# A change to a kernel

A Trainium2 kernel in raw Bass. Each change is traced through the code before it is run; then its result is given, and at the end why.

## The inputs

From the reference program:

~~~python
D_MODEL = 1024
BATCH = 1
SEQ = 512
DEPTH = 1
CHUNK = 64
Q_BLOCK = 128
DA_HEADS = 4
DA_HEAD_DIM = 64
DA_WIDTH = DA_HEADS * 2 * DA_HEAD_DIM
SB_HEADS = 8
SB_HEAD_DIM = 64
SB_WIDTH = SB_HEADS * SB_HEAD_DIM
MIX_WIDTH = DA_WIDTH + SB_WIDTH
IN_WIDTH = 3 * DA_WIDTH + 3 * SB_WIDTH
REL_BUCKETS = 32
REL_MAX_DIST = 128
N_GROUPS = 4
EXPERTS_PER_GROUP = 8
N_EXPERTS = N_GROUPS * EXPERTS_PER_GROUP
TOP_K = 2
EXPERT_HIDDEN = 512
MOE_BLOCK = 256
EPS = 1e-6
CTX_LEN = 256
GRID_W = 64
FOURIER_GROUPS = 4
FOURIER_GROUP_DIM = 128
FOURIER_WIDTH = FOURIER_GROUPS * FOURIER_GROUP_DIM
MLA_HEADS = 8
QK_NOPE_DIM = 64
QK_ROPE_DIM = 32
V_HEAD_DIM = 64
Q_LORA_RANK = 256
KV_LORA_RANK = 128
MIX_WIDTH_2 = FOURIER_WIDTH + MLA_HEADS * V_HEAD_DIM
KV_COL = FOURIER_WIDTH + Q_LORA_RANK
IN_WIDTH_2 = FOURIER_WIDTH + Q_LORA_RANK + KV_LORA_RANK + QK_ROPE_DIM
D_FF = -(-8 * D_MODEL // (3 * 256)) * 256
ROPE_BASE = 10000.0
NORM_EPS = 1e-6
_drawn_inputs = setup_inputs
def setup_inputs(seed=0):
    out = dict(first_inputs(seed))
    for name, value in second_inputs(seed + 1).items():
        if name != "x":
            out[name + "_2"] = value
    return out
def setup_inputs(seed=0):
    import zlib
    import numpy as np
    out = dict(_drawn_inputs(seed))
    spreads = {}
    factors = {'qn_g': 2.677,
     'kn_g': 3.153,
     'lam_q1': 62.068,
     'sb_out_g': 2.824,
     'b_router_g': 53.608,
     'b_router_e': 6.544,
     'ctx_2': 3.155,
     'g_q_a_2': 8.0,
     'g_kv_a_2': 2.978,
     'lam_k2': 2.77,
     'subln_g': 4.071,
     'g_ffn': 2.86,
     'b_ada_2': 3.83,
     'g_post_mix_2': 4.877,
     'g_pre_ffn_2': 3.261,
     'g_post_ffn_2': 4.54}
    for name, (base, spread) in spreads.items():
        noise = np.random.default_rng([zlib.crc32(name.encode()), seed]).standard_normal(out[name].shape)
        drawn = base * np.exp(spread * noise) if base else spread * noise
        out[name] = __import__('jax').numpy.asarray(drawn.astype(out[name].dtype))
    for name, factor in factors.items():
        out[name] = (out[name] * factor).astype(out[name].dtype)
    return out
~~~

## The kernel

This version passes the check below. Parts that the changes do not touch are left out, as marked.

~~~python
from contextlib import ExitStack
import numpy as np
import concourse.bass as bass
from concourse import mybir
F32 = mybir.dt.float32
F32R = mybir.dt.float32r
SBUF_BYTES = 229376
I32 = mybir.dt.int32
ALU = mybir.AluOpType
ACT = mybir.ActivationFunctionType
AX = mybir.AxisListType.X
EPS = 1e-6
# ... lines 13 to 20 left out
N_PARAM = 927
C_ID, C_BLK, C_ONE, C_NTRI, C_NONE, C_STRI, C_REV, C_IOTA, C_IE, C_THR, C_PERM, C_I99, C_THH, C_FOLD, C_END = (
    0, 128, 256, 384, 512, 640, 768, 896, 1024, 1056, 1064, 1192, 1200, 1208, 1272)
class Steps:
    def __init__(self, e, sem):
        self.e, self.sem, self.n = e, sem, 0
    def __call__(self, ins):
        self.n += 1
        ins.then_inc(self.sem, 1)
        self.e.wait_ge(self.sem, self.n)
# ... lines 31 to 36 left out
def mm(e, o, l, r, first, last):
    return e.matmul(o, l, r, start=first, stop=last, skip_group_check=True)
def acc(e, o, pairs):
    for k, (l, r) in enumerate(pairs):
# ... lines 41 to 46 left out
def program(nc, I, out):
    ctx = ExitStack()
    with ctx:
        body(nc, ctx, I, out)
def body(nc, ctx, I, out):
    base, end = {}, [-(-(SBUF_BYTES - nc.sbuf_bytes_remaining) // 32) * 32]
    def sb(name, shape, dt=F32):
# ... lines 54 to 56 left out
        return nc.alloc_sbuf_tensor_at(name, shape, dt, offset=base[name])
    def again(name, shape, on, at=0):
        return nc.alloc_sbuf_tensor_at(name, shape, F32R, offset=base[on] + 4 * at)
    def sem(name):
        return ctx.enter_context(nc.semaphore(name))
    ring = sb("ring", [128, NSLOT, SLOT])
    X = sb("X", [128, 4, 1024])
# ... lines 64 to 67 left out
    TMP = sb("TMP", [128, 4096])
    CST = sb("CST", [128, C_END])
    PRM = sb("PRM", [128, N_PARAM + 320])
# ... lines 71 to 74 left out
    P = [ps[:, b, :] for b in range(8)]
# ... lines 76 to 83 left out
    rev = CST[:, C_REV:C_REV + 128]
    iota = CST[:, C_IOTA:C_IOTA + 128]
    iexp = CST[:, C_IE:C_IE + 32]
    thr, thh = CST[:, C_THR:C_THR + 7], CST[:, C_THH:C_THH + 7]
    i99 = CST[:, C_I99:C_I99 + 8]
    perm = CST[:, C_PERM:C_PERM + 128]
    fold, fold_t = (CST[:, C_FOLD + 32 * k:C_FOLD + 32 * k + 32] for k in range(2))
    at = [0]
    def prm(n):
        at[0] += n
        assert at[0] <= N_PARAM + 320
        return PRM[:, at[0] - n:at[0]]
    g_attn, g_ffn, g_pre, g_pref, g_post, g_postf = (prm(8) for _ in range(6))
    qg, kg, sbg, slg, kvg = (prm(1) for _ in range(5))
    qag = prm(2)
    bada = prm(48)
    cc = prm(16).rearrange("p (k r) -> p k r", r=2)
    lam = prm(256)
    brt = prm(36)
    WR = prm(512).rearrange("p (c n) -> p c n", c=8)
    RB = prm(4)[0:32, :]
    assert at[0] == N_PARAM
    MOD = prm(96).rearrange("p (k r) -> p k r", r=2)
    Am = prm(16).rearrange("p (k r) -> p k r", r=2)
    Af = prm(8)
    GPm, GPf = prm(8), prm(8)
    ss, rs = prm(4), prm(4)
    sso, rso = prm(16), prm(16)
    nlam = prm(1)
    lt = prm(4)
    mx, nm, zz, rz = (prm(6) for _ in range(4))
    gate = prm(8).rearrange("p (j t) -> p j t", j=2)
    S = prm(8).rearrange("p (j t) -> p j t", j=2)
    small = prm(64)
# ... lines 118 to 124 stand in the diff
    HH, HL = (again(n, [128, 8, 512], o) for n, o in (("HH", "B23"), ("HL", "TO")))
    dq, dk, sq, sk = (B3[:, 2048 * m:2048 * m + 2048].rearrange("p (m n) -> p m n", m=4) for m in range(4))
    dv = B1[:, 0:2048].rearrange("p (t n) -> p t n", t=4)
    sv = B1[:, 2048:4096].rearrange("p (t n) -> p t n", t=4)
    QX = ring[:, 4, :].rearrange("p (s m n) -> p s m n", s=2, m=4)
    dq1, sq1 = QX[:, 0], QX[:, 1]
    UH, UL = ([again(f"{n}{k}", [128, 1024], "ring", SLOT * 3 + 2048 * k + a) for k in range(2)] for n, a in (("UH", 0), ("UL", 1024)))
    NORM = [[TMP[:, 1024 + 1024 * k + 512 * j:1536 + 1024 * k + 512 * j] for j in range(2)] for k in range(2)]
    TB = TO[:, 0:2048].rearrange("p (h n) -> p h n", h=4)
    OD = TO[:, 2048:4096].rearrange("p (t n) -> p t n", t=4)
    lj = LW[:, 256:320]
    CS = LW[:, 0:256].rearrange("p (k r) -> p k r", r=32)
    ce = small[:, 0:16].rearrange("p (k r) -> p k r", r=2)
    AD = [B2[:, 2048 + 512 * g:2560 + 512 * g] for g in range(3)]
    E = [[TMP[:, 1024 * k + 512 * j:1024 * k + 512 * j + 512] for j in range(2)] for k in range(3)]
    WT = [TMP[:, 3072 + 512 * k:3584 + 512 * k] for k in range(2)]
    DA = [(qt, h) for qt in (3, 2, 1, 0) for h in range(4)]
    oT = B2.rearrange("p (c n) -> p c n", c=8)
    LP = [TMP[:, 1280 * k:1280 * k + 1280] for k in range(2)]
    AE = [TMP[:, 2560:3840], B2[:, 0:1280], ring[:, 3, 2560:3840]]
    LH = [again("LH0", [128, 1280], "ring", SLOT * 3), again("LH1", [128, 1280], "B1")]
    LL = [again("LL0", [128, 1280], "ring", SLOT * 3 + 1280), again("LL1", [128, 1280], "TO", 512)]
    TRI = again("TRI", [128, 256], "ring", SLOT * 3 + 3840)
    ntr, nor = TRI[:, 0:128], TRI[:, 128:256]
    off = [0, 512, 896, 1152]
    grp = [(0, 512), (512, 896), (896, 1280)]
    blocks = [[0], [1], [2, 3]]
    odv = TO[:, 2048:4096].rearrange("p (g n) -> p g n", n=128)
    jk = LW[:, 256:384]
    OH_, OL_ = (again(n, [128, 8, 512], "B23", 4096 + 4096 * k) for k, n in enumerate(("OH", "OL")))
    VH, VL = ([again(f"{n}{k}", [128, 1024], "B1", 2048 * k + a) for k in range(2)] for n, a in (("VH", 0), ("VL", 1024)))
    WO_BANKS = [[0, 1, 2, 3], [6, 7, 4, 5]]
    h2T = B3[:, 0:4096].rearrange("p (c n) -> p c n", c=8)
    LT = TMP[:, 3584:4096]
# ... lines 159 to 161 left out
    SL = TMP[0:64, 0:512]
    HG = [TMP[0:64, 512 + 512 * k:1024 + 512 * k] for k in range(2)]
    HT = [TMP[:, 1536 + 256 * k:1792 + 256 * k].rearrange("p (f n) -> p f n", f=4) for k in range(2)]
    YS = [TMP[:, 2048 + 512 * k:2560 + 512 * k] for k in range(2)]
# ... lines 166 to 170 left out
    def tmp(*shape):
        n = int(np.prod(shape))
        w = TMP[:, dat[0]:dat[0] + n]
# ... lines 174 to 187 left out
    OX = [TMP[:, 256 * j:256 * j + 256].rearrange("p (t n) -> p t n", t=4) for j in range(2)]
    XX = TMP[:, 512:1024].rearrange("p (c n) -> p c n", c=8)
    SX, HX, YX = TMP[0:64, 1024:1536], TMP[0:64, 1536:2048], TMP[:, 2304:2816]
    TX = TMP[:, 2048:2304].rearrange("p (f n) -> p f n", f=4)
# ... lines 192 to 196 left out
    jc = TMP[:, 0:1024]
    hT = B1[:, :].rearrange("p (c n) -> p c n", c=8)
    DR = [B2[:, 128 * k:128 * k + 128] for k in range(4)]
    FT = B3[:, 0:1281]
# ... lines 201 to 206 left out
    RC, RSn = TMP[:, 3072:3584], TMP[:, 3584:4096]
    qa = TO[:, 0:1024].rearrange("p (m n) -> p m n", m=2)
    QSQ, qden = [TMP[:, 0:512], TMP[:, 512:1024]], TMP[:, 0:512]
# ... lines 210 to 215 left out
    xr, ur = TMP[:, 0:512], TMP[:, 512:1024]
    gpm = TO[:, 0:1024]
    gpf = TMP[:, 3072:4096]
    DG = [B2[:, 2048 + 512 * n:2560 + 512 * n] for n in range(4)]
    UT = [TMP[:, 0:512], TMP[:, 2048:2560]]
    UO = [TMP[:, 2560:2816], TMP[:, 2816:3072]]
    AG, FS = [TMP[:, 512:1024], TMP[:, 1024:1536]], TMP[:, 1536:2048]
    AM = [B3[0:1, 1408:1536], B3[0:1, 1536:1664]]
    PT = [B[:, 0:3072].rearrange("p (k n) -> p k n", k=6) for B in (B1, B3)]
    E2 = [TMP[:, 768 * k:768 * k + 768] for k in range(3)]
    sc = 96.0 ** -0.5
    yt = TMP[:, 1024:2048]
    XH, XL = (again(n, [128, 8, 512], "ring", SLOT * k) for n, k in (("XH", 3), ("XL", 4)))
    WH = [again(f"WH{k}", [128, 2048], o, 0) for k, o in enumerate(("B1", "TO"))]
    WL = [again(f"WL{k}", [128, 2048], o, 2048) for k, o in enumerate(("B1", "TO"))]
    xn3 = B3[:, 4096:8192].rearrange("p (t n) -> p t n", t=4)
    HF = [TMP[:, 2048 + 256 * k:2304 + 256 * k] for k in range(4)]
    aT = B23[:, 0:11264].rearrange("p (f n) -> p f n", f=22)
    SG = [TMP[:, 2048 + 512 * k:2560 + 512 * k] for k in range(2)]
    items = [I["w_in"][m] for m in range(6)]
    I_ADA = len(items)
    items += [I["w_ada_2"][b] for b in range(12)]
    I_WO = len(items)
    items += [I["w_o"][h] for h in range(2)]
    I_EXP = len(items)
    for x in range(NE):
        items += [I["w1"][x], I["w3"][x], I["w2"][x]]
    I_IN2 = len(items)
    items += [I["w_in_2"][:, 0:3328], I["w_b_2"], I["w_in_2"][:, 3328:7424]]
    I_OUT = len(items)
    items += [I["w_out_2"][h] for h in range(2)]
    I_GU = len(items)
    items += [I["w_gu_2"][b] for b in range(11)]
    I_DN = len(items)
    items += [I["w_down_2"][:, 4096 * b:min(4096 * b + 4096, 22528)] for b in range(6)]
    where, before, landed = [], [], []
    line_up, count = [0, 1, 2], [0] * (NSLOT + 3)
    for i in range(len(items)):
        line_up = {I_EXP + 1: [3, 4], I_EXP + 5: [NSLOT + 2, NSLOT + 1, NSLOT]}.get(i, []) + line_up
        if i == I_IN2:
            line_up = [k for k in line_up if k < 3]
        if i == I_EXP + 57:
            line_up.remove(NSLOT + 2)
        k = line_up.pop(0)
        line_up.append(k)
        before.append(max([j for j in range(i) if where[j] == k], default=None))
        where.append(k)
        count[k] += 16
        landed.append(count[k])
    last_in_TO = max(j for j in range(len(items)) if where[j] == NSLOT + 2)
    def slot_at(i, lo, hi):
        k = where[i]
        return ring[:, k, lo:hi] if k < NSLOT else (B3[:, 0:4096], B3[:, 4096:8192], TO)[k - NSLOT][:, lo:hi]
    def slot(i, n, cols, at=0):
        return slot_at(i, at, at + n * cols).rearrange("p (c n) -> p c n", c=n)
    i1, iw, i0 = I_IN2, I_IN2 + 1, I_IN2 + 2
    W1, W0 = slot(i1, 8, 416), slot(i0, 8, 512)
    WQ = slot(iw, 2, 768)
    WKV = slot_at(iw, 1536, 2560)
    WF, FC = slot_at(iw, 2560, 3072), slot_at(iw, 3072, 3328)
    wv = WKV[:, 512:1024]
    WO2 = [slot(I_OUT + h, 8, 512) for h in range(2)]
    slot_in = [sem(f"slot{k}_in") for k in range(NSLOT + 3)]
# ... lines 279 to 284 stand in the diff
        sem(n) for n in ("xT_mm", "hT_hi", "hT_lo", "proj_hi", "proj_lo", "proj_mm"))
    dn_act, dn_mm, dqk_out, dv_out, sq_out, sk_out, sv_out = (
        sem(n) for n in ("dn_act", "dn_mm", "dqk_out", "dv_out", "sq_out", "sk_out", "sv_out"))
    tb_mm, tb_cp, lam_dot, lam_exp, lam_set, cs_exp, cs_set = (
        sem(n) for n in ("tb_mm", "tb_cp", "lam_dot", "lam_exp", "lam_set", "cs_exp", "cs_set"))
    da_s, da_max, da_exp, da_w, da_T, da_wt, da_o, od_out = (
        sem(n) for n in ("da_s", "da_max", "da_exp", "da_w", "da_T", "da_wt", "da_o", "od_out"))
    ada_mm, ada_row, ada_T, ada_mod, mod_set = (sem(n) for n in ("ada_mm", "ada_row", "ada_T", "ada_mod", "mod_set"))
    tri_set, sb_z, sb_log, sb_relu, sb_lsel, sb_split, sb_s, sb_exp, sb_asel, sb_o, sb_oT = (
        sem(n) for n in ("tri_set", "sb_z", "sb_log", "sb_relu", "sb_lsel", "sb_split", "sb_s", "sb_exp", "sb_asel", "sb_o", "sb_oT"))
    sbn_act, sbn_mm, sbn_out, od_sq, od_rs, od_nrm, od_T, od_hi, od_lo, so_hi, so_lo = (
        sem(n) for n in ("sbn_act", "sbn_mm", "sbn_out", "od_sq", "od_rs", "od_nrm", "od_T", "od_hi", "od_lo", "so_hi", "so_lo"))
    wo_hi, wo_lo, wo_mm, x1 = (sem(n) for n in ("wo_hi", "wo_lo", "wo_mm", "x1"))
    h2_sq, h2_rs, h2_T, h2c_act, h2c_dve, h2n, lg_mm, lg_cp, lg_T, rt_step, ms_set, rank_mm, s0_set = (
        sem(n) for n in ("h2_sq", "h2_rs", "h2_T", "h2c_act", "h2c_dve", "h2n", "lg_mm", "lg_cp", "lg_T", "rt_step", "ms_set", "rank_mm", "s0_set"))
    eg_sub, e2_sub, eg_exp, gate_set, si_set = (sem(n) for n in ("eg_sub", "e2_sub", "eg_exp", "gate_set", "si_set"))
    oh_set, ga_mm, ga_xt, up_mm, up_sl, up_hg, hg_T, ht_cp, dn_mm2, ys_cp = (
        sem(n) for n in ("oh_set", "ga_mm", "ga_xt", "up_mm", "up_sl", "up_hg", "hg_T", "ht_cp", "down_mm", "ys_cp"))
    y_out = [sem("y0_out"), sem("y1_out")]
    cleared = sem("cleared")
    ctx_in, cr_act, cr_dve, cT_mm, cT_dve = (sem(n) for n in ("ctx_in", "cr_act", "cr_dve", "cT_mm", "cT_dve"))
# ... lines 306 to 312 stand in the diff
                    sb_asel, sb_oT, sbn_act, sbn_mm, sbn_out, od_sq, od_rs, od_nrm, od_T, od_hi, od_lo, so_hi, so_lo, wo_hi, x1,
                    sb_o, wo_lo, wo_mm, h2_sq, h2_rs, h2_T, h2c_act, h2c_dve, lg_mm, lg_cp, lg_T]
    again_ = iter(spent)
    gb_in = [next(again_) for n in range(8)]
    ft_in, rope_in, out_done = (next(again_) for n in ("ft_in", "rope_in", "out_done"))
    xo, xo_act, xo_T, hT_dve, hT_act = (next(again_) for n in ("xo", "xo_act", "xo_T", "hT_dve", "hT_act"))
    qa_mm, qa_act, qa_dve, qn_mm, kv_mm, kr_act, kvn_act, kvn_mm, kvn_dve = (
        next(again_) for n in ("qa_mm", "qa_act", "qa_dve", "qn_mm", "kv_mm", "kr_act", "kvn_act", "kvn_mm", "kvn_dve"))
    qr_mm, q_dve, q_act, kr_mm, kr_dve, pos_mm, pos_act, pos_dve, tu_mm, tu_dve = (
        next(again_) for n in ("qr_mm", "q_dve", "q_act", "kr_mm", "kr_dve", "pos_mm", "pos_act", "pos_dve", "tu_mm", "tu_dve"))
    v_mm, v_act, k_mm, k_dve, k_act, kr_pool = (next(again_) for n in ("v_mm", "v_act", "k_mm", "k_dve", "k_act", "kr_pool"))
    dg_set, sp_mm, sp_cp, cw_mm, cw_cp, fi_mm, fi_cp, eo_set, fc_mm, fc_cp, ft_mm, ft_cp, fo_cp = (
        next(again_) for n in ("dg_set", "sp_mm", "sp_cp", "cw_mm", "cw_cp", "fi_mm", "fi_cp", "eo_set", "fc_mm", "fc_cp", "ft_mm", "ft_cp", "fo_cp"))
    ml_s, ml_max, ml_e, ml_n, ml_T, ml_pt, ml_o, ml_cat = (
        next(again_) for n in ("ml_s", "ml_max", "ml_e", "ml_n", "ml_T", "ml_pt", "ml_o", "ml_cat"))
    wout_mm, gm_act, gm_dve, x3_act, x3n = (next(again_) for n in ("wout_mm", "gm_act", "gm_dve", "x3_act", "x3n"))
    h3_T, h3_act, h3_dve, h3_hi, h3_lo = (next(again_) for n in ("h3_T", "h3_act", "h3_dve", "h3_hi", "h3_lo"))
    ws_hi, ws_lo, gu_mm, sg_act, at_dve, as_hi, as_lo, down_mm, gf_act, gf_dve = (
        next(again_) for n in ("ws_hi", "ws_lo", "gu_mm", "sg_act", "at_dve", "as_hi", "as_lo", "ffn_down_mm", "gf_act", "gf_dve"))
    def consumed(j):
        if j < I_ADA:
            return proj_lo, 4 * j + 4
        if j < I_WO:
            return ada_mm, j - I_ADA + 1
        if j < I_EXP:
            return wo_lo, 4 * (j - I_WO) + 4
        if j < I_IN2:
            return (dn_mm2 if (j - I_EXP) % 3 == 2 else up_mm), (j - I_EXP) // 3 + 1
        if j < I_OUT:
            return (kv_mm, 2) if j == i1 else (k_mm, 4) if j == iw else (fi_mm, 4)
        if j < I_GU:
            return wout_mm, 8
        if j < I_DN:
            return ws_lo, 2 * (j - I_GU) + 2
        return ws_lo, 22 + 2 * (j - I_DN) + 2
    def passes(step):
        def go(e):
            n = e.alloc_register("passes")
            e.reg_load(n, SMI[0:1, 8:9])
            with e.If_ne(n, 0):
                with e.Fori(0, e.snap(n, min_val=1, max_val=NOVF)):
                    step(e)
        return go
    def sp_pass(e):
        for s in (go_dve, go_pe, go_act):
            e.sem_inc(s, 1)
        e.wait_ge(ov_dve, 1)
        x = e.value_load(icell[:, 0:1], min_val=0, max_val=NE - 1)
        y = e.value_load(icell[:, 1:2], min_val=NE * CAP, max_val=(NTILE - 1) * CAP)
        e.dma_start(WX[0], I["w1"][bass.ds(x, 1)].rearrange("e p n -> p (e n)")).then_inc(ov_w1, 16)
        e.dma_start(WX[1], I["w3"][bass.ds(x, 1)].rearrange("e p n -> p (e n)")).then_inc(ov_w3, 16)
        e.dma_start(WX[2], I["w2"][bass.ds(x, 1)].rearrange("e p n -> p (e n)")).then_inc(ov_w2, 16)
        e.wait_ge(ov_act, 2)
        for h in range(2):
            e.dma_start(ydram[bass.ds(y, CAP), 512 * h:512 * h + 512], YX[64 * h:64 * h + 64, :]).then_inc(ov_y, 16)
        e.wait_ge(ov_y, 32)
        for s in (ov_dve, ov_pe, ov_act, ov_w1, ov_w3, ov_w2, ov_y):
            e.sem_clear(s)
    def sync(e):
        def load(i):
# ... lines 373 to 385 stand in the diff
            e.wait_ge(*consumed(before[i]))
            load(i)
        e.wait_ge(sb_o, 4)
        load(I_EXP + 1)
        load(I_EXP + 2)
        for i in range(I_EXP + 3, I_EXP + 5):
            e.wait_ge(*consumed(before[i]))
            load(i)
        e.wait_ge(wo_mm, 32)
        load(I_EXP + 5)
        load(I_EXP + 6)
        e.wait_ge(lg_mm, 1)
        load(I_EXP + 7)
        for i in range(I_EXP + 8, i0):
            if i == I_EXP + 72:
                e.wait_ge(*consumed(last_in_TO))
                e.dma_start(crows, I["ctx_2"][0].rearrange("(t p) n -> p t n", p=128)).then_inc(ctx_in, 16)
            e.wait_ge(*consumed(before[i]))
            load(i)
        e.wait_ge(up_mm, 12)
        for s in spent:
            e.sem_clear(s)
        e.nop().then_inc(cleared, 1)
        for k in range(2):
            e.wait_ge(y_out[k], NE * 16)
        e.wait_ge(si_set, 1)
        passes(sp_pass)(e)
        e.nop().then_inc(ov_done, 1)
        e.wait_ge(xo, 8)
        load(i0)
        e.dma_start(FT, I["FT"]).then_inc(ft_in, 16)
        e.dma_start(TMP[:, 3072:4096], I["ROPE"]).then_inc(rope_in, 16)
        for i in range(I_OUT, len(items)):
            e.wait_ge(*consumed(before[i]))
            load(i)
        for k in range(4):
            for c, n in ((slice(0, 1024), 2),) if k < 3 else ((slice(0, 512), 2), (slice(512, 1024), 4)):
                e.wait_ge(gf_dve, 2 * k + n)
                e.dma_start(out[0, 128 * k:128 * k + 128, c], X[:, k, c]).then_inc(out_done, 16)
# ... lines 425 to 441 left out
        e.wait_ge(gate_set, 1)
        e.wait_ge(ov_done, 1)
        for k in range(4):
            for j in range(2):
                e.indirect_dma_start(out=GB[2 * k + j], out_offset=None, in_=ydram,
                                     in_offset=bass.IndirectOffsetOnAxis(ap=SI[:, j, k:k + 1], axis=0)).then_inc(gb_in[2 * k + j], 16)
        e.wait_ge(kr_dve, 3)
        e.wait_ge(cx_dve, 3)
        e.wait_ge(qa_dve, 2)
        for h in range(1, 8):
            e.tensor_copy(KB[h][64:96, :], KR).then_inc(kr_pool, 1)
    def pe_pass(e):
        e.wait_ge(go_pe, 1)
        e.sem_clear(go_pe)
        e.wait_ge(ov_dve, 1)
        for c in range(8):
            m = acc(e, P[0][:, 64 * c:64 * c + 64], [(xn[:, i, 128 * c:128 * c + 128], OX[0][:, i, :]) for i in range(4)])
        m.then_inc(ov_pe, 1)
        e.wait_ge(ov_dve, 2)
        e.wait_ge(ov_w1, 16)
        e.wait_ge(ov_w3, 16)
        for c in range(8):
            for r, w in ((64, WX1), (0, WX3)):
                m = mm(e, P[2][r:r + 64, :], XX[:, c, :], w[:, c, :], c == 0, c == 7)
        m.then_inc(ov_pe, 1)
        e.wait_ge(ov_dve, 3)
        for f in range(4):
            m = e.transpose(P[4][:, 64 * f:64 * f + 64], HX[:, 128 * f:128 * f + 128], ident[0:64, 0:64])
        m.then_inc(ov_pe, 1)
        e.wait_ge(ov_dve, 4)
        e.wait_ge(ov_w2, 16)
        for f in range(4):
            for h in range(2):
# ... lines 475 to 493 stand in the diff
        for n in range(24):
            kind, u = n // 4, n % 4
# ... lines 496 to 501 stand in the diff
                for k in range(4):
                    for c in range(2):
                        q = slice(128 * k, 128 * k + 128)
                        m = three(e, P[4 + k], HH[:, 2 * u + c, q], HL[:, 2 * u + c, q], hi[:, c, :], lo[:, c, :],
                                  u == 0 and c == 0, u == 3 and c == 1)
                m.then_inc(proj_mm, 1)
            else:
                hi, lo = (w.rearrange("p (c n) -> p c n", c=8) for w in (hi, lo))
                if kind in (0, 1) and n >= 3:
                    e.wait_ge(dqk_out, 2 * (n - 2) if n - 3 < 4 else 8 + n - 6)
                if n == 12:
                    e.wait_ge(dqk_out, 12)
                if n >= 15:
                    e.wait_ge(sq_out, 2 * min(n - 14, 4))
                if n == 19:
                    e.wait_ge(sk_out, 1)
                e.wait_ge(proj_lo, n + 1)
                for c in range(8):
                    if n == 0:
# ... lines 521 to 526 stand in the diff
                head_norm(n - 1)
        e.wait_ge(tbr_in, 64)
        for h in range(4):
            if h == 0:
                e.wait_ge(sk_out, 4)
            mm(e, P[h], rev, TBR[h], True, True).then_inc(tb_mm, 1)
        e.wait_ge(dqk_out, 12)
        e.wait_ge(zero_set, 4)
        for i in range(18):
            if i < 16:
                qt, h = DA[i]
                w, p = 128 * qt + 128, 2 * (i % 2)
                if i < 2:
                    e.wait_ge(tb_cp, 2 * i + 2)
                else:
                    e.wait_ge(da_max, 3 * (i - 2) + 2)
                for j in range(2):
                    m = mm(e, P[p + j][:, 0:w], (dq, dq1)[j][:, h, 128 * qt:128 * qt + 128], dk[:, h, 0:w], True, True)
                m.then_inc(da_s, 1)
            if i >= 2:
                qt, h = DA[i - 2]
                if i == 2:
                    e.wait_ge(sv_out, 4)
                if i - 2 <= 11:
                    e.wait_ge(ada_mod, 2 * (i - 2) + 1)
                e.wait_ge(da_w, 4 * (i - 2) + 4)
                for c in range(qt + 1):
                    t = e.transpose(P[4][:, 128 * c:128 * c + 128], E[(i - 2) % 3][0][:, 128 * c:128 * c + 128], ident)
                t.then_inc(da_T, 1)
            if i < 12:
                if i == 0:
                    e.wait_ge(cs_set, 4)
                    e.wait_ge(sv_out, 4)
                else:
# ... lines 561 to 599 left out
        for i in range(10):
# ... lines 601 to 622 left out
            if i >= 3 and i % 2:
# ... lines 624 to 629 left out
                for c in range(4):
                    for j, x in enumerate((2 * m, 2 * m + 1)):
# ... lines 632 to 667 left out
        for c in range(8):
            if c == 0:
                e.wait_ge(x1, 8)
            for k in range(4):
                t = e.transpose(P[c][:, 128 * k:128 * k + 128], X[:, k, 128 * c:128 * c + 128], ident)
# ... lines 673 to 688 left out
        def gather(p):
# ... lines 690 to 693 left out
            for n in range(2):
                if p:
                    e.wait_ge(ga_xt, 2 * p - 1 + n)
                for q in range(4):
                    c = 4 * n + q
                    m = acc(e, P[n][:, 128 * q:128 * q + 128], [(xn[:, i, 128 * c:128 * c + 128], OH[k][:, i, :]) for i in range(4)])
# ... lines 700 to 775 left out
        for k in range(4):
            e.wait_ge(xo_act, 4 * k + 4)
            for h in range(2):
                for q in range(4):
                    m = mm(e, P[2 * k + h][:, 128 * q:128 * q + 128], X[:, k, 512 * h + 128 * q:512 * h + 128 * q + 128], DR[k], True, True)
# ... lines 781 to 992 left out
            if f >= 5 or f == 2:
                e.wait_ge(at_dve, max(f - 3, 1))
            gate_up(f, slice(0, 512), (b, b + 1), lambda c: None)
        def down(f, k, w, q):
            x = f % 8
            wh, wl = (v[w][:, :].rearrange("p (c n) -> p c n", c=2) for v in (WH, WL))
            e.wait_ge(as_lo, f + 1)
            for h in range(2):
                m = three(e, P[2 * k + h], XH[:, x, 128 * k:128 * k + 128], XL[:, x, 128 * k:128 * k + 128],
                          wh[:, q, 512 * h:512 * h + 512], wl[:, q, 512 * h:512 * h + 512], f == 0, f == 21)
            m.then_inc(down_mm, 1)
        for g in range(9):
            e.wait_ge(ws_lo, 22 + g + 1)
            for q in range(2):
                for k in range(4):
                    if g == 0 and q == 0:
                        e.wait_ge(at_dve, (19, 20, 21, 22)[k])
                    down(2 * g + q, k, g % 2, q)
        e.wait_ge(ws_lo, 33)
        for k, qs in ((0, (0, 1)), (1, (0, 1)), (0, (2, 3)), (1, (2, 3)), (2, range(4)), (3, range(4))):
            for q in qs:
                down(18 + q, k, (9 + q // 2) % 2, q % 2)
    def act_pass(e):
        e.wait_ge(go_act, 1)
        e.sem_clear(go_act)
        e.wait_ge(ov_pe, 2)
        e.activation(SX, P[2][64:128, :], ACT.Silu).then_inc(ov_act, 1)
        e.wait_ge(ov_pe, 4)
        e.activation(YX, P[6], ACT.Copy).then_inc(ov_act, 1)
    def scalar(e):
        def ln_exp_table():
            e.add_instruction(mybir.InstLoadActFuncSet(
                name=nc.get_next_instruction_name(), engine=e.engine, act_func_set_id=LN_EXP, ins=[], outs=[]))
        def ln(dst, src, n):
# ... lines 1027 to 1047 stand in the diff
            if u == 0:
                e.wait_ge(slot_in[where[n // 4]], landed[n // 4])
            if n >= 2:
                e.wait_ge(proj_mm, n - 1)
            e.activation(UH[n % 2][:, :].rearrange("p (c n) -> p c n", c=src.shape[1]), src, ACT.Copy).then_inc(proj_hi, 1)
        e.wait_ge(prm_in, 16)
        for c in range(8):
            if c == 2:
                proj_high(0)
            e.wait_ge(xT_mm, c + 1)
            e.activation(HH[:, c, :], P[c], ACT.Identity, scale=g_attn[:, c:c + 1]).then_inc(hT_hi, 1)
        for n in range(24):
            if 4 <= n < 4 + NOVF:
                if n == 4:
                    e.wait_ge(zero_set, 1)
                e.dma_start(ydram[CAP * (NE + n - 4):CAP * (NE + n - 3), :].rearrange("p (m n) -> p m n", m=2),
                            dq[64:128, 0:2, :]).then_inc(zero_out, 16)
            if n < 23:
                proj_high(n + 1)
            if 1 <= n <= 8:
                j = n - 1
                if j >= 2:
                    e.wait_ge(dqk_out, 2 * (j - 1) if j - 2 < 4 else 8 + j - 5)
                e.wait_ge(proj_mm, n)
                e.activation(NORM[j % 2][0], P[j % 3], ACT.Square).then_inc(dn_act, 1)
                e.wait_ge(dn_mm, j + 1)
                ln(NORM[j % 2][1], P[3], 64).then_inc(dn_act, 1)
                e.wait_ge(dn_act, 3 * j + 2)
                rsqrt(NORM[j % 2][1]).then_inc(dn_act, 1)
            if 13 <= n <= 16:
                e.wait_ge(proj_mm, n)
                for j, d in enumerate((sq, sq1)):
                    r = slice(64 * j, 64 * j + 64)
                    e.activation(d[r, n - 13, :], P[(n - 1) % 3][r, :], ACT.Copy, scale=0.125).then_inc(sq_out, 1)
# ... lines 1082 to 1087 left out
        e.activation(ce, cc, ACT.Exp, scale=-1.0).then_inc(cs_exp, 1)
        for i in range(18):
# ... lines 1090 to 1097 left out
            if i < 16:
                w, k = 128 * DA[i][0] + 128, i % 3
                e.wait_ge(da_max, 3 * i + 3)
                for j in range(2):
                    e.activation(E[k][j][:, 0:w], E[k][j][:, 0:w], ACT.Exp, bias=nm[:, 2 * k + j:2 * k + j + 1],
                                 accum_out=zz[:, 2 * k + j:2 * k + j + 1]).then_inc(da_exp, 1)
# ... lines 1104 to 1106 left out
        def wo_norm(m):
# ... lines 1108 to 1112 left out
            e.activation(TO[:, 0:512], oT[:, 4 + m, :], ACT.Square).then_inc(sbn_act, 1)
# ... lines 1114 to 1134 left out
        for i in range(10):
            for g in (2, 1, 0):
                lo, hi = grp[g]
                if i < 8:
# ... lines 1139 to 1144 left out
                    e.activation(d, d, ACT.Exp, scale=-1.0).then_inc(sb_log, 1)
# ... lines 1146 to 1160 left out
            if i == 8:
                e.wait_ge(zero_out, 16 * NOVF)
                wo_high(0)
                e.wait_ge(lam_set, 3)
                for m in range(4):
                    e.wait_ge(od_T, m + 1)
                    e.activation(OH_[:, m, :], P[m % 3], ACT.Identity, scale=slg).then_inc(od_hi, 1)
# ... lines 1168 to 1175 left out
        for k in range(4):
            e.wait_ge(x1, 5 + k)
            e.activation(junk, X[:, k, :], ACT.Square, accum_out=ss[:, k:k + 1]).then_inc(h2_sq, 1)
            e.wait_ge(h2_sq, k + 1)
        ln(rs, ss, 1024).then_inc(h2_rs, 1)
        e.wait_ge(h2_rs, 1)
        rsqrt(rs).then_inc(h2_rs, 1)
        for c in range(1, 8, 2):
            e.wait_ge(h2_T, c + 1)
            e.activation(h2T[:, c, :], P[c], ACT.Identity, scale=g_ffn[:, c:c + 1]).then_inc(h2c_act, 1)
        e.wait_ge(h2_rs, 2)
        for k in range(4):
            e.activation(xn[:, k, :], X[:, k, :], ACT.Identity, scale=rs[:, k:k + 1]).then_inc(h2n, 1)
# ... lines 1189 to 1193 left out
        for x in range(NE + 1):
            if x == 24:
                ln_exp_table()
                e.wait_ge(ctx_in, 16)
                for k in range(2):
                    e.activation(TMP[:, 3072:4096], crows[:, k, :], ACT.Square, accum_out=sso[:, k:k + 1]).then_inc(cr_act, 1)
# ... lines 1200 to 1220 left out
        e.activation(LW[:, 0:256], P[0][:, 0:256], ACT.Square).then_inc(cx_act, 1)
# ... lines 1222 to 1232 left out
        def turned_rows(k):
            e.wait_ge(xo_T, 2 * k + 2)
            for c in range(4, 8):
                e.activation(hT[:, c, 128 * k:128 * k + 128], P[2 * k + 1][:, 128 * c - 512:128 * c - 384], ACT.Identity,
                             scale=Am[:, c, 0:1], bias=MOD[:, c, 0:1]).then_inc(hT_act, 1)
        ln_exp_table()
        e.wait_ge(ov_done, 1)
        for k in range(4):
            e.wait_ge(xo, 2 * k + 2)
            e.activation(jc, X[:, k, :], ACT.Square, accum_out=ss[:, k:k + 1]).then_inc(xo_act, 1)
            e.wait_ge(xo_act, 4 * k + 1)
            ln(rs[:, k:k + 1], ss[:, k:k + 1], 1024).then_inc(xo_act, 1)
            e.wait_ge(xo_act, 4 * k + 2)
            rsqrt(rs[:, k:k + 1]).then_inc(xo_act, 1)
            e.wait_ge(xo_act, 4 * k + 3)
            e.activation(DR[k], ident, ACT.Identity, scale=rs[:, k:k + 1]).then_inc(xo_act, 1)
# ... lines 1249 to 1252 left out
        for m in range(2):
            e.wait_ge(qa_mm, m + 1)
            e.activation(QSQ[m], P[m], ACT.Square).then_inc(qa_act, 1)
# ... lines 1256 to 1261 left out
        e.activation(NORM[0][0], P[3], ACT.Square).then_inc(kvn_act, 1)
# ... lines 1263 to 1286 left out
        for m, b in enumerate((6, 7, 0, 1)):
# ... lines 1288 to 1319 left out
        for i in range(34):
# ... lines 1321 to 1331 left out
            if i < 32:
# ... lines 1333 to 1340 left out
                e.activation(E2[k], psf[:, 512 * p:512 * p + 768], ACT.Exp, bias=nm[:, k:k + 1], scale=sc,
                             accum_out=zz[:, k:k + 1]).then_inc(ml_e, 1)
# ... lines 1343 to 1360 left out
        def modulated_half(s):
            r = slice(256 * s, 256 * s + 256)
            for c in range(9):
                if c in (2, 3, 6, 7):
# ... lines 1365 to 1368 left out
                    e.activation(HF[c % 4], P[b][:, 256 * (c % 2):256 * (c % 2) + 256], ACT.Identity,
                                 scale=Af[:, c:c + 1], bias=MOD[:, 24 + c:25 + c, 0]).then_inc(h3_act, 1)
# ... lines 1371 to 1374 left out
        def row_rms(y, k, done, n):
            e.activation(junk, y, ACT.Square, accum_out=ss[:, k:k + 1]).then_inc(done, 1)
            e.wait_ge(done, n + 1)
            ln(rs[:, k:k + 1], ss[:, k:k + 1], 1024).then_inc(done, 1)
            e.wait_ge(done, n + 2)
            rsqrt(rs[:, k:k + 1]).then_inc(done, 1)
        for k in range(4):
# ... lines 1382 to 1388 left out
            row_rms(X[:, k, :], k, x3_act, 3 * k)
# ... lines 1390 to 1407 left out
            rows_high(f)
        for g in range(9):
            ffn_high(22 + g + 1)
            for q in range(2):
                if 2 * g + q + 4 < 22:
                    rows_high(2 * g + q + 4)
        ffn_high(32)
        for k in range(4):
            e.wait_ge(down_mm, (78, 80, 84, 88)[k])
            row_rms(psf[:, 1024 * k:1024 * k + 1024], k, gf_act, 3 * k)
    def v_pass(e):
        e.wait_ge(go_dve, 1)
        e.sem_clear(go_dve)
        step = Steps(e, ov_step)
        step(e.tensor_scalar(itf, itf, 1.0, None, ALU.add))
        step(e.tensor_scalar(cmpx, incl[0:1, :], itf[0:1, :], None, ALU.is_le))
        step(e.tensor_reduce(cell[:, 0:1], cmpx, AX, ALU.add))
        step(e.tensor_scalar(cell[:, 1:2], itf[0:1, :], float(CAP), float(NE * CAP), ALU.mult, ALU.add))
        step(e.tensor_copy(icell, cell))
        step(e.tensor_scalar(basex, itf, -float(CAP), -float(NE * CAP), ALU.mult, ALU.add))
        for j in range(2):
            step(e.scalar_tensor_tensor(out=OX[j], in0=bc(S[:, j, :], CAP), scalar=basex, in1=mid(iota[:, 0:CAP], 4),
                                        op0=ALU.add, op1=ALU.is_equal))
        e.tensor_tensor(OX[0], OX[0], OX[1], ALU.add).then_inc(ov_dve, 1)
        e.wait_ge(ov_pe, 1)
        e.tensor_tensor(XX, P[0].rearrange("p (c n) -> p c n", c=8), bc(g_ffn, CAP), ALU.mult).then_inc(ov_dve, 1)
        e.wait_ge(ov_act, 1)
        e.tensor_tensor(HX, P[2][0:64, :], SX, ALU.mult).then_inc(ov_dve, 1)
        e.wait_ge(ov_pe, 3)
        e.tensor_copy(TX, P[4][:, 0:256].rearrange("p (f n) -> p f n", f=4)).then_inc(ov_dve, 1)
        e.sem_clear(ov_step)
    def vector(e):
        def minus(dst, src, high):
            return e.tensor_tensor(dst, src, high, ALU.subtract)
# ... lines 1442 to 1455 stand in the diff
            hi, lo = (x[n % 2][:, :].rearrange("p (c n) -> p c n", c=src.shape[1]) for x in (UH, UL))
            e.wait_ge(proj_hi, n + 1)
            minus(lo, src, hi).then_inc(proj_lo, 1)
        for c in range(8):
            if c == 2:
                proj_low(0)
            e.wait_ge(hT_hi, c + 1)
# ... lines 1463 to 1468 stand in the diff
                j = n - 1
                e.wait_ge(dn_act, 3 * j + 3)
                den = NORM[j % 2][1]
                if j < 4:
                    for d, r in ((dq, slice(0, 64)), (dq1, slice(64, 128))):
                        times(d[r, j, :], P[j % 3][r], qg[r], den[r], ALU.mult).then_inc(dqk_out, 1)
                else:
                    times(dk[:, j - 4, :], P[j % 3], kg, den, ALU.mult).then_inc(dqk_out, 1)
            if 17 <= n <= 20:
                if n == 17:
                    e.wait_ge(brow_out, 16)
                e.wait_ge(proj_mm, n)
                e.tensor_copy(sk[:, n - 17, :], P[(n - 1) % 3]).then_inc(sk_out, 1)
        for h in range(4):
            e.wait_ge(tb_mm, h + 1)
            e.tensor_copy(TB[:, h, :], P[h]).then_inc(tb_cp, 1)
        e.wait_ge(tb_cp, 4)
        e.memset(TB[0:64, :, 448:512], NEG).then_inc(tb_cp, 1)
        for j in range(2):
            e.tensor_tensor_reduce(lj, lam[:, 128 * j:128 * j + 64], lam[:, 128 * j + 64:128 * j + 128], 1.0, 0.0,
                                   ALU.mult, ALU.add, lt[:, j:j + 1]).then_inc(lam_dot, 1)
            e.wait_ge(lam_dot, j + 1)
        e.wait_ge(lam_exp, 1)
        e.tensor_tensor(nlam, lt[:, 3:4], lt[:, 2:3], ALU.subtract).then_inc(lam_set, 1)
        e.wait_ge(lam_set, 1)
        e.tensor_scalar(nlam, nlam, -0.2, None, ALU.add).then_inc(lam_set, 1)
        e.tensor_scalar(slg, slg, 0.8, None, ALU.mult).then_inc(lam_set, 1)
        e.wait_ge(cs_exp, 1)
        step = Steps(e, cs_set)
        step(e.tensor_scalar(ce, ce, 1.0, None, ALU.add))
        step(e.reciprocal(ce, ce))
        step(e.memset(CS, 0.0))
        e.tensor_tensor(CS[:, :, 0:2], cc, ce, ALU.mult).then_inc(cs_set, 1)
# ... lines 1502 to 1597 left out
        for n in range(8):
# ... lines 1599 to 1603 left out
            if n % 4 == 3:
                h = n // 4
                for k in range(4):
                    xs = X[:, k, 512 * h:512 * h + 512]
# ... lines 1608 to 1630 left out
        tt(L, pl[:, :, 0:36], bc(rs, 36), ALU.mult)
        tt(L2, pl[:, :, 64:100], bc(rs, 36), ALU.mult)
# ... lines 1633 to 1641 left out
        for j, hot in enumerate((oh1, oh2)):
# ... lines 1643 to 1694 left out
        for k, sh in enumerate((1, 2, 4, 8, 16)):
# ... lines 1696 to 1766 left out
        for k in range(4):
            for j in range(2):
# ... lines 1769 to 1771 left out
                times(X[:, k, :], GB[2 * k + j], gate[:, j, k:k + 1], X[:, k, :], ALU.add).then_inc(xo, 1)
# ... lines 1773 to 1787 left out
        for k, d in enumerate((CW, SW)):
# ... lines 1789 to 1813 left out
        for m, b in enumerate((6, 7, 0, 1)):
            e.wait_ge(k_mm, m + 1)
            e.tensor_copy(KB[2 * m][0:64, 256:768], P[b][0:64, :]).then_inc(k_dve, 1)
        for n, g in enumerate((GPm, GPm, GPf, GPf)):
# ... lines 1818 to 1893 left out
        def gained(k, gp, c, done, n):
            times(yt[:, c], psf[:, 1024 * k:1024 * k + 1024][:, c], rs[:, k:k + 1], gp[:, c], ALU.mult).then_inc(done, 1)
            e.wait_ge(done, n + 1)
            e.tensor_tensor(X[:, k, c], X[:, k, c], yt[:, c], ALU.add).then_inc(done, 1)
        e.wait_ge(sp_cp, 4)
        for k in range(4):
# ... lines 1900 to 1908 left out
            e.tensor_scalar(xn3[:, k, :], X[:, k, :], rs[:, k:k + 1], None, ALU.mult).then_inc(x3n, 1)
# ... lines 1910 to 1938 left out
def constants():
# ... lines 1940 to 1979 left out
    return {"CST": c, "OHB": ohb, "FT": ft, "ROPE": np.tile(rope, (4, 1))}
# ... lines 1981 to 2022 left out
def kernel(**inputs):
# ... lines 2024 to 2026 left out
    arrays, I = {}, {}
# ... lines 2028 to 2031 left out
    given["PRM"] = packed(host)
    for n, a in given.items():
        arrays[f"in_{n}"] = a
        I[n] = nc.dram_tensor(f"in_{n}", a.shape, mybir.dt.from_np(a.dtype), kind="ExternalInput").ap()
    out = nc.dram_tensor("out_0", (1, 512, 1024), F32, kind="ExternalOutput").ap()
    program(nc, I, out)
    r = _run(nc, [arrays], core_ids=[0])
    return r.results[0]["out_0"]
~~~

## The check

Each version is built for the chip and then run in the instruction-level simulator with its race detector on. The run must end, and the outputs must be finite and agree with the reference within bounds. A version can fail by a data race, a semaphore race, a deadlock, NaN or inf, wrong values, a read of memory that it has not written, or a refusal by the build. The simulator fills memory that was never written with NaN and refuses most reads of bytes that still belong to an earlier tile. The race detector takes semaphore waits and drains, with what follows from them, as order. Queue order serves between TensorE's matmuls and transposes, except in the row-tile case below; on another engine it does not order a compute instruction's write after an earlier compute instruction's read, whatever the distance. It also counts as data races, when nothing orders them, two engines on one PSUM bank and 32-partition quadrant, reads included; two matmuls from different row tiles of one tiling mode into one bank and quadrant; and two Pool instructions in which different Q7 cores both read or both write the same 16 partitions, the cores being counted from each operand's start partition. A wait on an engine's compute instruction covers its earlier compute instructions. Most reads of SBUF or PSUM bytes last written under another tensor's name are refused, padding included.

## Change 1, to the kernel above

~~~diff
--- before.py
+++ after.py
@@ -118,7 +118,7 @@
     epsc = prm(1)
     incl = prm(32)
     xn = B1[:, :].rearrange("p (t n) -> p t n", t=4)
-    junk = TMP[:, 0:1024]
+    junk, JX = TMP[:, 0:1024], TMP[:, 1024:2048]
     OHB = TMP[0:32, 3072:3712]
     TBR = [TMP[:, a:a + 512] for a in (0, 512, 3072, 3584)]
     brs = B3[0:4, 6144:6784]
@@ -279,6 +279,7 @@
     x_in = [sem(f"x{t}_in") for t in range(4)]
     prm_in, cst_in, ohb_in, brow_out, tbr_in, zero_out = (
         sem(n) for n in ("prm_in", "cst_in", "ohb_in", "brow_out", "tbr_in", "zero_out"))
+    x_sq, xs_act = sem("x_sq"), sem("xs_act")
     eps_set, zero_set, x_rstd, xn_act, xn_dve, qg_set, brow_mm, brow_cp = (
         sem(n) for n in ("eps_set", "zero_set", "x_rstd", "xn_act", "xn_dve", "qg_set", "brow_mm", "brow_cp"))
     xT_mm, hT_hi, hT_lo, proj_hi, proj_lo, proj_mm = (
@@ -306,7 +307,7 @@
     cx_mm, cx_act, cx_dve = (sem(n) for n in ("cx_mm", "cx_act", "cx_dve"))
     go_dve, go_pe, go_act, ov_dve, ov_pe, ov_act, ov_w1, ov_w3, ov_w2, ov_y, ov_step, ov_done = (
         sem(n) for n in ("go_dve", "go_pe", "go_act", "ov_dve", "ov_pe", "ov_act", "ov_w1", "ov_w3", "ov_w2", "ov_y", "ov_step", "ov_done"))
-    spent = x_in + [prm_in, cst_in, ohb_in, brow_out, tbr_in, zero_out, eps_set, x_rstd, xn_act, xn_dve, qg_set, brow_mm, brow_cp,
+    spent = x_in + [prm_in, cst_in, ohb_in, brow_out, tbr_in, zero_out, eps_set, x_rstd, x_sq, xs_act, xn_act, xn_dve, qg_set, brow_mm, brow_cp,
                     xT_mm, hT_hi, hT_lo, proj_hi, proj_lo, proj_mm, dn_act, dn_mm, dqk_out, dv_out, sq_out, sk_out, sv_out,
                     tb_mm, tb_cp, lam_dot, lam_exp, lam_set, cs_exp, cs_set, da_s, da_max, da_exp, da_w, da_T, da_wt, da_o, od_out,
                     ada_mm, ada_row, ada_T, ada_mod, tri_set, sb_z, sb_log, sb_relu, sb_lsel, sb_split, sb_s, sb_exp,
@@ -373,13 +374,14 @@
             e.dma_start(slot_at(i, 0, items[i].shape[1]), items[i]).then_inc(slot_in[where[i]], 16)
         for t in range(4):
             e.dma_start(X[:, t, :], I["x"][0, 128 * t:128 * t + 128, :]).then_inc(x_in[t], 16)
+        e.dma_start(PRM[:, 0:N_PARAM], I["PRM"]).then_inc(prm_in, 16)
         for i in range(3):
             load(i)
         e.wait_ge(brow_cp, 2)
         e.dma_start(bdram, brs).then_inc(brow_out, 16)
         e.wait_ge(brow_out, 16)
-        e.wait_ge(xn_act, 2)
-        e.wait_ge(xn_dve, 2)
+        e.wait_ge(xn_act, 1)
+        e.wait_ge(xn_dve, 3)
         for h in range(4):
             e.dma_start(TBR[h], bass.AP(tensor=bdram.tensor, offset=640 * h, ap=[[1, 128], [1, 512]])).then_inc(tbr_in, 16)
         for i in range(3, I_EXP + 1):
@@ -475,19 +477,16 @@
                 m = mm(e, P[6][64 * h:64 * h + 64, :], TX[:, f, :], WX2[:, f, 512 * h:512 * h + 512], f == 0, f == 3)
         m.then_inc(ov_pe, 1)
     def tensor(e):
-        e.wait_ge(ohb_in, 16)
-        e.wait_ge(prm_in, 16)
-        mm(e, P[6][0:4, :], RB, OHB[:, 0:512], True, True)
-        mm(e, P[7][0:4, 0:128], RB, OHB[:, 512:640], True, True).then_inc(brow_mm, 1)
-        e.wait_ge(xn_act, 2)
-        e.wait_ge(xn_dve, 2)
         e.wait_ge(cst_in, 16)
-        for c in range(8):
-            if c == 6:
-                e.wait_ge(brow_cp, 2)
-            for k in range(4):
+        for k in range(4):
+            if k == 2:
+                e.wait_ge(xn_act, 1)
+            else:
+                e.wait_ge(xn_dve, (1, 2, 0, 3)[k])
+            for c in range(8):
                 t = e.transpose(P[c][:, 128 * k:128 * k + 128], xn[:, k, 128 * c:128 * c + 128], ident)
-            t.then_inc(xT_mm, 1)
+                if k == 3:
+                    t.then_inc(xT_mm, 1)
         def head_norm(j):
             e.wait_ge(dn_act, 3 * j + 1)
             mm(e, P[3], blk, NORM[j % 2][0], True, True).then_inc(dn_mm, 1)
@@ -496,6 +495,8 @@
             hi, lo = UH[n % 2][:, :], UL[n % 2][:, :]
             if kind in (2, 5):
                 hi, lo = (w.rearrange("p (c n) -> p c n", c=2) for w in (hi, lo))
+                if n == 8:
+                    e.wait_ge(brow_cp, 2)
                 if u == 0 and kind == 5:
                     e.wait_ge(dv_out, 4)
                 e.wait_ge(proj_lo, n + 1)
@@ -521,6 +522,11 @@
                         e.wait_ge(hT_lo, c + 1)
                     m = three(e, P[n % 3], hi[:, c, :], lo[:, c, :], HH[:, c, :], HL[:, c, :], c == 0, c == 7)
                 m.then_inc(proj_mm, 1)
+                if n == 0:
+                    e.wait_ge(ohb_in, 16)
+                    e.wait_ge(prm_in, 16)
+                    mm(e, P[6][0:4, :], RB, OHB[:, 0:512], True, True)
+                    mm(e, P[7][0:4, 0:128], RB, OHB[:, 512:640], True, True).then_inc(brow_mm, 1)
             if 1 <= n <= 8:
                 if n >= 2:
                     e.wait_ge(dn_act, 3 * (n - 2) + 2)
@@ -1027,21 +1033,23 @@
             return e.activation(dst, src, ACT.Ln, scale=1.0 / n, bias=epsc[0:src.shape[0], :])
         def rsqrt(dst):
             return e.activation(dst, dst, ACT.Exp, scale=-0.5)
-        e.dma_start(PRM[:, 0:N_PARAM], I["PRM"]).then_inc(prm_in, 16)
         e.dma_start(CST[:, :], I["CST"]).then_inc(cst_in, 16)
         e.dma_start(OHB, I["OHB"]).then_inc(ohb_in, 16)
         ln_exp_table()
         e.wait_ge(eps_set, 1)
         for t in range(4):
-            e.wait_ge(x_in[t], 16)
-            e.activation(junk, X[:, t, :], ACT.Square, accum_out=ss[:, t:t + 1]).then_inc(x_rstd, 1)
-            e.wait_ge(x_rstd, 3 * t + 1)
+            if t % 2:
+                e.wait_ge(x_sq, t // 2 + 1)
+            else:
+                e.wait_ge(x_in[t], 16)
+                e.activation(junk, X[:, t, :], ACT.Square, accum_out=ss[:, t:t + 1]).then_inc(xs_act, 1)
+                e.wait_ge(xs_act, t // 2 + 1)
             ln(rs[:, t:t + 1], ss[:, t:t + 1], 1024).then_inc(x_rstd, 1)
-            e.wait_ge(x_rstd, 3 * t + 2)
+            e.wait_ge(x_rstd, 2 * t + 1)
             rsqrt(rs[:, t:t + 1]).then_inc(x_rstd, 1)
-        e.wait_ge(x_rstd, 12)
-        for k in (1, 3):
-            e.activation(xn[:, k, :], X[:, k, :], ACT.Identity, scale=rs[:, k:k + 1]).then_inc(xn_act, 1)
+            if t == 2:
+                e.wait_ge(x_rstd, 6)
+                e.activation(xn[:, 2, :], X[:, 2, :], ACT.Identity, scale=rs[:, 2:3]).then_inc(xn_act, 1)
         def proj_high(n):
             w, u = slot(n // 4, 8, 512), n % 4
             src = w[:, 2 * u:2 * u + 2, :] if n // 4 in (2, 5) else w[:, :, 128 * u:128 * u + 128]
@@ -1442,14 +1450,17 @@
         def times(dst, src, s, other, op1):
             return e.scalar_tensor_tensor(out=dst, in0=src, scalar=s, in1=other, op0=ALU.mult, op1=op1)
         e.memset(epsc, EPS).then_inc(eps_set, 1)
-        for k in (0, 2):
-            e.wait_ge(x_rstd, 3 * k + 3)
+        for j, k in enumerate((0, 1, 3)):
+            if j < 2:
+                t = 2 * j + 1
+                e.wait_ge(x_in[t], 16)
+                if j:
+                    e.wait_ge(x_sq, 1)
+                e.tensor_tensor_reduce(JX, X[:, t, :], X[:, t, :], 1.0, 0.0, ALU.mult, ALU.add, ss[:, t:t + 1]).then_inc(x_sq, 1)
+            e.wait_ge(x_rstd, 2 * k + 2)
             e.tensor_scalar(xn[:, k, :], X[:, k, :], rs[:, k:k + 1], None, ALU.mult).then_inc(xn_dve, 1)
         e.wait_ge(prm_in, 16)
         e.tensor_scalar(qg, qg, 0.125, None, ALU.mult).then_inc(qg_set, 1)
-        e.wait_ge(brow_mm, 1)
-        e.tensor_copy(brs[:, 0:512], P[6][0:4, :]).then_inc(brow_cp, 1)
-        e.tensor_copy(brs[:, 512:640], P[7][0:4, 0:128]).then_inc(brow_cp, 1)
         def proj_low(n):
             w, u = slot(n // 4, 8, 512), n % 4
             src = w[:, 2 * u:2 * u + 2, :] if n // 4 in (2, 5) else w[:, :, 128 * u:128 * u + 128]
@@ -1463,6 +1474,10 @@
             times(HL[:, c, :], P[c], g_attn[:, c:c + 1], HH[:, c, :], ALU.subtract).then_inc(hT_lo, 1)
         e.wait_ge(qg_set, 1)
         for n in range(24):
+            if n == 1:
+                e.wait_ge(brow_mm, 1)
+                e.tensor_copy(brs[:, 0:512], P[6][0:4, :]).then_inc(brow_cp, 1)
+                e.tensor_copy(brs[:, 512:640], P[7][0:4, 0:128]).then_inc(brow_cp, 1)
             if n < 23:
                 proj_low(n + 1)
             if 1 <= n <= 8:
~~~

### Trace

1. Hunks in order.
 - `junk, JX`: new view JX = TMP[:, 1024:2048].
 - Semaphores `x_sq` and `xs_act` are made, and inserted in `spent` after `x_rstd`.
 - SP: the PRM load moves here, after the four x loads; the TBR gate becomes `xn_act` 1 and `xn_dve` 3.
 - PE start: the two brow matmuls (P[6], P[7]) leave; the transposes run k outer and c inner, with `xT_mm` counted at k == 3 only.
 - PE: `brow_cp` 2 is waited at n == 8; the brow matmuls are issued after projection n == 0.
 - ACT: PRM DMA removed; squares only for t = 0, 2; Ln/Exp for all t; xn[2] only.
 - DVE: squares of t = 1, 3 into JX, ss; xn rows 0, 1, 3; brow copies move to n == 1.

2. ACT counts.
 - t=0: Square raises `xs_act` to 1 and the wait is `t // 2 + 1` = 1. Ln makes `x_rstd` 1, wait 2*0+1 = 1, Exp makes 2.
 - t=1: `x_sq` ≥ 1, Ln makes 3, wait 3, Exp 4.
 - t=2: Square makes `xs_act` 2, wait 2; Ln 5, wait 5, Exp 6; wait 6; then xn[2] raises `xn_act` to 1.
 - t=3: `x_sq` ≥ 2, Ln 7, wait 7, Exp 8.

 The second Square overwrites `junk`, and ACT has already waited `xs_act` 1, so the write-write pair is ordered. Each Ln reads an ss column after the wait on its writer; each Exp works in place after a wait on the Ln. The counts agree.

3. DVE counts.
 - j=0, k=0: t=1, `x_in[1]`, reduce makes `x_sq` 1; wait `x_rstd` 2; xn[0], `xn_dve` 1.
 - j=1, k=1: t=3, `x_in[3]`, wait `x_sq` 1, reduce makes 2; wait `x_rstd` 4; xn[1], `xn_dve` 2.
 - j=2, k=3: wait `x_rstd` 8; xn[3], `xn_dve` 3.

 Can the two engines wait in a circle? ACT's t=1 needs `x_sq` 1, which DVE raises before any wait on `x_rstd`. ACT's t=3 needs `x_sq` 2, which DVE raises after `x_rstd` 2, already given at t=0. DVE's 4 needs only `x_sq` 1. No circle. Each of these counters has one incrementing engine, so no foreign increment can meet a wait.

4. Is the reduce legal and read-safe? `e.tensor_tensor_reduce(JX, X[:, t, :], X[:, t, :], 1.0, 0.0, ALU.mult, ALU.add, ss[:, t:t + 1])` has the argument form of the lam dot. Both inputs are SBUF at partition 0, so they start in one quadrant; the Trainium skill's page on VectorE warns only of inputs in different quadrants. X rows are loaded by `x_in[t]`, which is waited. JX is output only. DVE also reads X[:, 0, :], waiting on `x_rstd` 2, which follows ACT's `x_in[0]` wait. For X[:, 1, :] and X[:, 3, :] DVE has waited itself. ACT reads X[:, 2, :] after its own wait.

5. TMP sharing. junk 0:1024, JX 1024:2048, OHB 3072:3712, TBR at 0, 512, 3072 and 3584, NORM 1024:3072.
 - JX against NORM[0]: ACT's first `activation(NORM[j % 2][0], P[j % 3], ACT.Square)` at n=1 waits `proj_mm` 1, which follows PE's `xn_dve` 3, later on DVE than both reduces. Closed.
 - TBR against junk: SP waits `xn_act` 1, whose instruction comes after the last Square. Closed.
 - TBR against OHB: SP waits `brow_cp` 2, which follows `brow_mm`, raised by the second reader of OHB. PE completes matmuls in program order, so the first reader is covered too. Closed.

6. PE transposes. The tuple (1, 2, 0, 3)[k] gives `xn_dve` 1 for k=0, 2 for k=1, and 3 for k=3; k=2 takes `xn_act` 1. These match the rows in steps 2 and 3. Bank c receives columns 128k for k = 0..3; only the k=3 transpose raises `xT_mm`, reaching c+1 in c order. Does a first_mm in bank c destroy earlier columns? The Trainium skill's PSUM page says only bits are cleared, not data, and nothing accumulates here. ACT reads P[c] at `xT_mm` c+1 while PE's remaining transposes write banks above c only. No collision. The old wait for `brow_cp` at c == 6 guarded P[6], P[7] from the earlier brow result, which no longer precedes these transposes.

7. Brow matmuls after n == 0. They write P[6][0:4] and P[7][0:4], banks read earlier by ACT (HH) and DVE (HL). During n=0 PE waits `hT_lo` c+1 up to 8, and each HL write follows `hT_hi` c+1. So both readers are finished with P[6], P[7]. The K=32 tile meets earlier full-height transposes in those banks, ordered through that same semaphore chain. PE's own waits for `ohb_in` and `prm_in` cover RB and OHB.

 Next writers of the two banks: n = 1..7 use P[n % 3], and head_norm uses P[3]. At n=8, P[4 + k] is written after `e.wait_ge(brow_cp, 2)`, which covers both DVE copies. Later writers follow n=8 on PE. Closed.

8. Deadlock through the moved copies? DVE at n=1 waits `brow_mm` before `proj_low(2)`. PE needs for n=0 only `proj_lo` 1 and `hT_lo` 8, both raised before DVE's n=1, plus input DMAs. PRM is issued by SP before any SP wait. PE at n=8 needs `brow_cp`, given at DVE n=1. SP blocks on `brow_cp` 2 before load(3), but items 0..2 serve n = 0..11, and load(3) needs `proj_lo` 4 anyway. No cycle.

9. brs = B3[0:4, 6144:6784] lies in sk. The sk copies at n=17 wait `brow_out` 16, so the DMA's read of brs is complete. HH takes 4096 words at the start of B23 and HL lies in TO; dq and dk end at 4096 in B3 and sq at 6144. No other printed writer touches brs between n=1 and n=17.

10. PRM on the SP queue. ACT's first PRM use, `scale=g_attn`, follows `e.wait_ge(prm_in, 16)`; DVE waits before qg, and its g_attn use is later. epsc, ss and rs lie beyond N_PARAM = 927, so the DMA does not overlap the epsc memset. xn in B1 is overwritten by dv only after n=8 projections, themselves after all transposes.

11. `spent` grows by two in the middle, so reused names shift by two from `xo_act` on. The order through `xo` = `x_rstd` is unchanged. SP clears after `up_mm` 12, far downstream of every `x_sq` and `xs_act` wait on ACT and DVE. The printed semaphore names come to somewhat over 120, plus the slot semaphores, below the 256 on the core, of which some are reserved. The Pool lines at the start and some SP lines are left out; whether they wait on the changed counters is not visible.

12. Weighing: counts, banks and TMP regions close. The riskiest new access is the brow write into P[6], P[7] after n == 0; `e.wait_ge(hT_lo, c + 1)` closes it ahead and the n == 8 `brow_cp` wait closes it behind. No fault was found; the forecast is a pass, with the omitted Pool lines as the remaining doubt.

Verdict before the run: it passes the check (chance of passing: 90 in 100).

### Result

The version passed the check. It also gave the right result on a Trainium2 chip.

## Why change 1 passed

A near version failed with a data race:

~~~text
RaceCondition: Single-core race (core 0)
WRITE(TMP_54) without proper synchronization with prior op WRITE(TMP_54) which is DVE instruction #2, but this WRITE is only synchronized with DVE instructions through #1.
Prior Instruction I-2294 : DVE TENSOR_TENSOR_REDUCE wait:S[x1_in]>=16 out=[dt.float32@TMP_54_set+1024:[[4096, 128], [1, 1024]], dt.float32@PRM_56_set+1064:[[1247, 128], [1, 1]]] in=[dt.float32@X_50_set+1024:[[4096, 128], [1, 1024]], dt.float32@X_50_set+1024:[[4096, 128], [1, 1024]], 0, 1] isa_opcode=174 verify=True op_name=TENSOR_TENSOR_REDUCE rd1_en=True subdim=0 shape=CustomDveShape.TTSS imm2=0.0 row=1 perf_max=0 stateful=False 
[cut]
~~~

From that version to this one:

~~~diff
--- before.py
+++ after.py
@@ -381,6 +381,6 @@
         e.dma_start(bdram, brs).then_inc(brow_out, 16)
         e.wait_ge(brow_out, 16)
-        e.wait_ge(xn_act, 2)
-        e.wait_ge(xn_dve, 2)
+        e.wait_ge(xn_act, 1)
+        e.wait_ge(xn_dve, 3)
         for h in range(4):
             e.dma_start(TBR[h], bass.AP(tensor=bdram.tensor, offset=640 * h, ap=[[1, 128], [1, 512]])).then_inc(tbr_in, 16)
@@ -1455,4 +1455,6 @@
                 t = 2 * j + 1
                 e.wait_ge(x_in[t], 16)
+                if j:
+                    e.wait_ge(x_sq, 1)
                 e.tensor_tensor_reduce(JX, X[:, t, :], X[:, t, :], 1.0, 0.0, ALU.mult, ALU.add, ss[:, t:t + 1]).then_inc(x_sq, 1)
             e.wait_ge(x_rstd, 2 * k + 2)
~~~

The two DVE squares both write JX, `TMP[:, 1024:2048]`, so the second reduce must be ordered after the first. Apart from the wait for `x_in[3]`, which a load raises, the only other wait between them is `e.wait_ge(x_rstd, 2 * k + 2)` with k = 0, which needs `x_rstd` 2. ACT raises that count with the Ln and Exp of t = 0, before its first `e.wait_ge(x_sq, t // 2 + 1)`. It therefore says nothing about the reduce: ACT has by then seen DVE only through `eps_set`, the memset.

The passing version closes this with `if j:` / `e.wait_ge(x_sq, 1)`. The first reduce alone can bring `x_sq` to 1.

The near version lacks those two lines. It also keeps SP's `e.wait_ge(xn_act, 2)`, a count that the printed code raises only to 1; that is a second fault, which the message does not report and which does not touch JX. Its message names the prior writer, I-2294, a TENSOR_TENSOR_REDUCE waiting `x1_in` and writing TMP at +1024 for 1024 columns. That is JX for t = 1, DVE instruction #2. The later write is synchronized only "through #1", which matches the memset. The later instruction is cut from the message; of the printed writers of those columns only the t = 3 reduce fits, since the others come after PE's wait for `xn_dve` 3.

The rule comes from the check and the message: to the race detector, two writes to the same bytes on DVE need a semaphore wait or a drain between them, and queue position gives no order. The printed code reads nothing from JX as such, so damage on a chip from this race is not shown; the near version on a chip is not run.

The trace in hindsight. The forecast was right. Step 3 recorded the wait that decides it, "wait `x_sq` 1, reduce makes 2", but neither it nor step 4, "JX is output only", says that this wait orders two writes of JX. Step 2 treated the same write-write pair on `junk` explicitly. Step 12 chose the brow matmuls as the riskiest access, whereas the near version broke at JX.

Step 11's shift by two recounts: `xo` still takes `x_rstd`, and `xo_act` now takes `x_sq`.

Step 11 left the omitted Pool and SP lines open. The passing run settles them for the simulator, and the correct chip run shows the whole kernel giving the right result there.

To carry over. When row sums move to DVE with a shared throwaway output, check that a wait between two of the reduces covers the earlier one. A wait on another engine's count helps only if that engine's waits had by then already covered the earlier reduce, as a wait on a later compute instruction of DVE does.
